# A change to a kernel

A Trainium2 kernel in raw Bass. Each change is traced through the code before it is run; then its result is given, and at the end why.

## The inputs

From the reference program:

~~~python
D_MODEL = 1024
BATCH = 1
SEQ = 512
DEPTH = 1
DN_HEADS = 4
DN_HEAD_DIM = 128
DN_WIDTH = DN_HEADS * DN_HEAD_DIM
DN_CONV = 5
DN_CHUNK = 64
N_DIR = 2
SWA_Q_HEADS = 8
SWA_KV_HEADS = 2
SWA_HEAD_DIM = 64
SWA_WIDTH = SWA_Q_HEADS * SWA_HEAD_DIM
SWA_KV_WIDTH = SWA_KV_HEADS * SWA_HEAD_DIM
WINDOW = 128
BLOCK = 128
ROPE_THETA = 10000.0
EPS = 1e-6
MIX_WIDTH = DN_WIDTH + SWA_WIDTH
SPLITS = (DN_WIDTH, DN_WIDTH, DN_WIDTH, DN_WIDTH, N_DIR * DN_HEADS, N_DIR * DN_HEADS,
          SWA_WIDTH, SWA_KV_WIDTH, SWA_KV_WIDTH, SWA_WIDTH)
IN_WIDTH = 4 * DN_WIDTH + 2 * N_DIR * DN_HEADS + 2 * SWA_WIDTH + 2 * SWA_KV_WIDTH
MIX_WIDTH_2 = D_MODEL
ATT_WIDTH = MIX_WIDTH_2 // 2
GMLP_WIDTH = MIX_WIDTH_2 - ATT_WIDTH
ATT_HEAD_DIM = 64
N_ATT_HEADS = ATT_WIDTH // ATT_HEAD_DIM
N_GMLP_GROUPS = 8
GMLP_GROUP_DIM = GMLP_WIDTH // N_GMLP_GROUPS
CHUNK = 128
Q_BLOCK = 128
D_FF = 2816
CONV_WIDTH = 3
Q_END = ATT_WIDTH
K_END = 2 * ATT_WIDTH
V_END = 3 * ATT_WIDTH
def setup_inputs(seed=0):
    out = dict(first_inputs(seed))
    for name, value in second_inputs(seed + 1).items():
        if name != "x":
            out[name + "_2"] = value
    return out
def setup_inputs(seed=0):
    import zlib
    import numpy as np
    out = dict(_drawn_inputs(seed))
    spreads = {}
    factors = {'norm_w': 3.627,
     'dn_out_norm_w': 5.81,
     'swa_q_norm_w': 8.0,
     'swa_k_norm_w': 8.0,
     'swa_sinks': 8.0,
     'norm_mix_g_2': 3.922,
     'gmlp_norm_g_2': 31.745,
     'norm_ffn_g_2': 13.064,
     'conv_b_2': 27.709,
     'norm_final_g_2': 21.596,
     'b_spatial_2': 4.2,
     'b_forget_2': 3.957}
    for name, (base, spread) in spreads.items():
        noise = np.random.default_rng([zlib.crc32(name.encode()), seed]).standard_normal(out[name].shape)
        drawn = base * np.exp(spread * noise) if base else spread * noise
        out[name] = __import__('jax').numpy.asarray(drawn.astype(out[name].dtype))
    for name, factor in factors.items():
        out[name] = (out[name] * factor).astype(out[name].dtype)
    return out
~~~

## The kernel

This version passes the check below. Parts that the changes do not touch are left out, as marked.

~~~python
import math
import numpy as np
import concourse.bass as bass
from concourse import mybir
F32 = mybir.dt.float32
F32R = mybir.dt.float32r
BF16 = mybir.dt.bfloat16
ALU = mybir.AluOpType
ACT = mybir.ActivationFunctionType
AX = mybir.AxisListType
KB = 1024
BASE = 16512
# ... lines 13 to 106 left out
    def then_inc(self, sem, n):
        return self
# ... lines 109 to 116 left out
    def up(self, key):
        self.n += 1
        assert self.value.setdefault(key, self.n) == self.n, (self.sem.name, key)
        return self.sem
    def at(self, key):
        return self.sem, self.value.get(key, 1)
# ... lines 123 to 125 left out
    def wait_ge(self, sem, value):
        if self.seen.get(sem.name, 0) < value:
            self.seen[sem.name] = value
            self.e.wait_ge(sem, value)
class Ring:
    def __init__(self, emptied, held, at):
        self.emptied, self.held, self.at = emptied, held, at
    def over(self, ids):
        self.ids, self.i = list(ids), 0
    def take(self, key, by, hold=False):
        while self.ids[self.i % len(self.ids)] in self.held:
            self.i += 1
        b = self.ids[self.i % len(self.ids)]
        self.i += 1
        assert key not in self.at, key
        self.at[key] = (b, self.emptied[b])
        self.emptied[b] = by
        if hold:
            self.held.add(b)
    def let_go(self, key):
        self.held.discard(self.at[key][0])
def program(nc, x, xt, wflat, cfd, ppd, prd, wsd, tbd, seld, out):
    psum = [nc.alloc_psum_tensor(f"bank{i}", [128, 512], F32) for i in range(8)]
    def sb(name, shape, dt, kb):
        return nc.alloc_sbuf_tensor_at(name, shape, dt, offset=BASE + int(round(kb * KB)))
    NS = 4
    RAW = [sb(f"raw{i}", [128, 1024], F32, 4 * i) for i in range(NS)]
    WH = [sb(f"wh{i}", [128, 1024], F32R, 16 + 4 * i) for i in range(NS)]
    WL = [sb(f"wl{i}", [128, 1024], F32R, 32 + 4 * i) for i in range(NS)]
    C0 = 48
    CT = sb("consts", [128, NCF], F32, C0)
    PT_ = sb("pparams", [128, NPP], F32, C0 + 12)
    RT = sb("rparams", [128, NPR], F32, C0 + 13.125)
    GAIN = sb("gain", [128, 1024], F32, C0 + 16.25)
    NUb = sb("nub", [128, 128], BF16, C0 + 20.25)
    IDb = sb("idb", [128, 128], BF16, C0 + 20.75)
    M3 = sb("m3", [128, 384], F32, C0 + 21)
    CE = sb("ceps", [128, 2], F32, C0 + 22.5)
    small_at = [C0 + 22.625]
    def small(name, cols, shape=None):
        t = sb(name, shape or [128, cols], F32, small_at[0])
        small_at[0] += ((cols * 4 + 31) // 32 * 32) / KB
        assert small_at[0] <= C0 + 28
        return t
    Z0 = C0 + 28
    def zb(name, shape, dt, kb):
# ... lines 172 to 175 left out
        return sb(name, shape, dt, Z0 + kb)
# ... lines 177 to 180 left out
        a, _ = PP[name]
# ... lines 182 to 202 left out
    QHL = [sb(f"qhl{h}", [128, 512], F32R, 2 * h) for h in range(8)]
    KHH = [zb(f"khh{g}", [128, 512], F32R, 64 + 2 * g) for g in range(2)]
    KLL = [zb(f"kll{g}", [128, 512], F32R, 68 + 2 * g) for g in range(2)]
    BD = small("bd", 64, [128, 4, 16])
# ... lines 207 to 212 stand in the diff
        "beta", "nbeta", "ngc", "gg", "spa", "spb", "gc", "gl", "eg", "egl", "el", "beg"))
    EA = small("ea", 8)
    NSINK = small("nsink", 8)
    SSQ = small("ssq", 40, [128, 4, 10])
    RO = small("ro", 16, [128, 4, 4])
    MX = small("mx", 32, [128, 4, 8])
    DEN = small("den", 32, [128, 4, 8])
    ES = small("es", 32, [128, 4, 8])
    LT = small("lt", 32, [128, 4, 8])
    VSS = small("vss", 32, [128, 4, 8])
    MX2 = small("mx2", 32, [128, 4, 8])
    DN2 = small("dn2", 32, [128, 4, 8])
    SF = small("sf", 12, [128, 4, 3])
# ... lines 226 to 228 left out
        at = dict(zip(("XZ", "DD", "MR", "DT"), at))
# ... lines 230 to 245 left out
    WORK = [work(0, *four_at(zb, 32)), work(1, *four_at(sb, 16)), work(2, *four_at(sb, 32)),
            work(3, (zb, (112, 124)), two_at(zb, 108), two_at(sb, C0 + 16.25), two_at(zb, 104))]
# ... lines 248 to 251 left out
    OT = zb("ot", [128, 512], F32, 129)
    SCAN = [dict(VB=zb("vb0", [128, 512], F32, 68), KB_=zb("kb0", [128, 512], F32, 34), KD=zb("kd0", [128, 512], F32, 36),
                 NW=zb("nw0", [128, 512], F32, 38), VN=zb("vn0", [128, 512], F32, 40), S=zb("s0", [128, 512], F32, 112)),
# ... lines 255 to 260 stand in the diff
    XS2 = zb("xs2", [128, 4, 1024], F32, 48)
    QS = [zb(f"qs{i}", [128, 2, 512], F32R, 48 + 4 * i) for i in range(2)]
    KH2 = [zb(f"kh{i}", [128, 2, 512], F32R, 56 + 4 * i) for i in range(2)]
    KL2 = [zb(f"kl{i}", [128, 2, 512], F32R, 64 + 4 * i) for i in range(2)]
    VV = zb("vv", [128, 4, 8, 128], F32R, 72)
    U2 = zb("u2", [128, 4, 512], F32, 88)
    VG = zb("vg", [128, 4, 512], F32, 96)
# ... lines 268 to 274 left out
    P2 = [zb(f"p2{i}", [128, 512 - 128 * i], F32, (125, 127, 128.5, 129.5)[i]) for i in range(4)]
# ... lines 276 to 300 left out
    const_set = mark("const_set")
    w_hi, w_lo, dense = mark("w_hi"), mark("w_lo"), mark("dense")
    norm_a, norm_v, norm_p = mark("norm_a"), mark("norm_v"), mark("norm_p")
# ... lines 304 to 315 left out
    fg_p, fg_a, fg_v = mark("fg_p"), mark("fg_a"), mark("fg_v")
    fa_p, fa_a, fa_v, fa_g = mark("fa_p"), mark("fa_a"), mark("fa_v"), mark("fa_g")
# ... lines 318 to 341 left out
    BANK = {}
    emptied = [None] * 8
    held = set()
    G, BI = Ring(emptied, held, BANK), Ring(emptied, held, BANK)
    do = lambda *a: ORDER.append(a)
# ... lines 347 to 363 left out
        for _ in range(n):
# ... lines 365 to 413 left out
        for cb in range(4):
# ... lines 415 to 438 left out
    def invert(cb):
        take = lambda key, by, hold=False: BI.take(("inv", cb) + key, by, hold)
# ... lines 441 to 516 left out
        G.ids, G.i = ids, i
# ... lines 518 to 563 left out
    emptied[4], emptied[5], emptied[6], emptied[7] = (swa_a, ("pt", 31)), (swa_v, ("mx", 31)), (swa_a, ("pt", 30)), (swa_v, ("o", 3))
    BI.over(range(8))
    G = BI
# ... lines 567 to 570 left out
    def scan_step(d, r):
# ... lines 572 to 576 left out
        if r:
            BI.take(("qs", d, r), (scan_v, ("o", d, r)))
        if r < 3:
            BI.take(("s", d, r), (scan_v, ("s", d, r)))
        BI.take(("av", d, r), (scan_a, ("o0", d, r)) if o_first(d, r) else (scan_v, ("o0", d, r)))
        do("scan_o", d, r)
# ... lines 583 to 589 left out
    def dn_post(cb):
        do("dn_sq", cb)
# ... lines 592 to 594 left out
    def tok_out(u0, which, ks, n):
        for tb in range(4):
            G.take(("tok", u0, tb), (resid, (u0, tb)), True)
# ... lines 598 to 640 left out
    def out_last(i, u0, src, which, ks):
        for tb in range(4):
            G.take(("tok", u0, tb), (resid, (u0, tb)), True)
# ... lines 644 to 646 left out
        for tb in range(4):
# ... lines 648 to 650 left out
            if tb:
                do("scale", i, tb - 1)
# ... lines 653 to 659 left out
                w_ahead(u0 + 4)
        do("scale", i, 3)
    def late(which, tb):
# ... lines 663 to 669 stand in the diff
    w_ahead(U_V2 + 2)
    do("tok_a", U_V2, 0, "n1", SLOT0, 512)
    late("n1", 2)
# ... lines 673 to 684 left out
    G.take(("ch", U_F), (fg_v, "lf0"))
    do("narrow", "n1")
    do("forget")
# ... lines 688 to 704 left out
    def gm_units():
        for g in range(8):
            if g % 2 == 0:
                G.take(("gm", g), (gm_v, ("m", g + 1)))
            else:
                BANK[("gm", g)] = (BANK[("gm", g - 1)][0], None)
            do("gm", g)
            yield
    FA_S, FA_T, FA_O = (4, 5), 6, 7
    gg = gmlp()
    def qk_units(j):
        for what in range(2):
            u = U_QK2[j] + what
            w_ahead(u + 2)
            G.take(("ch", u), (qk_lo, ("k" if what else "q", j)))
            for part in range(4):
                do("ch_part", u, "n1", part)
                if part == 3:
                    do("qk2", j, what)
# ... lines 724 to 726 left out
    def tok_parts(u0, name):
        for tb in range(4):
            G.take(("tok", u0, tb), (proj, (name, tb)))
        for i in range(4):
            w_ahead(u0 + i + 2)
            for tb in range(4):
                do("tok_b", u0, i, "n1", SLOT0, 512, tb)
                if i == 3:
                    do("gelu", u0, tb)
                yield
    for n, _ in enumerate(in_turn(qk_units(0), qk_units(1))):
        if n == 3:
            G.take("cum_a", (fg_a, "lt"))
            do("cum_a")
        if n == 7:
            G.take("cum_b", (fg_v, "c"))
            do("cum_b")
        if n == 11:
            G.over((0, 1, 2, 3))
        if n == 13:
# ... lines 747 to 752 stand in the diff
    pace.update({16: 2, 17: 1, 18: 2, 19: 1, 20: 1, 21: 1})
    pace.update({n: 1 if n % 3 else 2 for n in range(22, 34)})
    sides = in_turn(tok_parts(U_VG, "vg"), qk_units(2), qk_units(3), tok_parts(U_U2, "u2"))
# ... lines 756 to 761 stand in the diff
            do("fa_t", n - 3)
        if n < 32:
            do("fa_exp", n)
        if 1 <= n < 33:
            do("fa_norm", n - 1)
        if n >= 8 and n % 2 == 0:
            step(gg)
        step(sides, pace.get(n, 0))
# ... lines 770 to 777 stand in the diff
    G.over((2, 3, 6, 7))
    gg = gm_units()
    for i in range(4):
        w_ahead(U_OUT2 + i + 2)
        if i == 1:
            do("fa_split", 3)
# ... lines 784 to 793 left out
    do("gain", 3)
    up_by = lambda u: (ffn_v, ((u - U_UP) // 2, (u - U_UP) % 2, 1))
    w_ahead(U_UP + 1)
    for u in (U_UP, U_UP + 1):
        G.take(("ch", u), up_by(u), True)
# ... lines 799 to 807 left out
    for j in range(1, 22):
        for half in range(2):
            u = U_UP + 2 * j + half
            w_ahead(u + 2)
            G.take(("ch", u), up_by(u))
# ... lines 813 to 818 left out
    for i in range(8):
        G.take(("down", i), None)
    for k in range(18):
# ... lines 822 to 824 left out
        do("down", k)
# ... lines 826 to 829 left out
    for tb in range(4):
        do("down_last", tb)
        do("finish", tb)
    do("end")
    def x_at(X, which, tb, half):
# ... lines 835 to 837 left out
        if slot[half * 4 + 3] == a + 3:
            return X[:, a:a + 4, ts]
        return X[:].rearrange("p (a b) n -> p a b n", b=2)[:, a // 2:d_ // 2 + 1:(d_ - a) // 2, :, ts]
# ... lines 841 to 847 left out
        qb = 3 - n % 4
# ... lines 849 to 853 left out
    def sync_engine(e):
        on = On(e)
# ... lines 856 to 903 left out
        def twice(j):
            if j > 1:
                on.wait_ge(*fa_p.at(("s", 8 * (j - 2) + 7)))
            for mark_, key, X in ((qk_hi, ("k", j, 1), KH2), (qk_lo, ("k", j), KL2)):
                on.wait_ge(*mark_.at(key))
                e.dma_start(X[j % 2][64:128, 0, :].bitcast(F32), X[j % 2][0:64, 0, :].bitcast(F32)).then_inc(s_twice[j % 2], 16)
# ... lines 910 to 915 stand in the diff
            on.wait_ge(*fin_v.at(("out", tb, 1)))
            e.dma_start(ov[:, tb, 512:1024], OUT[:, tb, 512:1024]).then_inc(s_out[1], 16)
        def end():
            on.wait_ge(s_out[0], 64)
            on.wait_ge(s_out[1], 64)
        return dict(begin=begin, load=load, x_again=x_again, b2_load=b2_load, twice=twice, gain=gain, finish=finish, end=end)
    def pool_engine(e):
        on = On(e)
# ... lines 924 to 952 left out
        def inv_mb(cb, d):
# ... lines 954 to 957 left out
            if d:
                both = W["MB"][0][:]
                e.tensor_tensor(both, both, W["MB"][1][:], ALU.add).then_inc(inv_g.up(("mb", cb)), 1)
# ... lines 961 to 966 left out
        def inv_d(cb, lvl):
# ... lines 968 to 972 left out
            e.tensor_tensor(to, blocks(WORK[cb]["DS"][:], s), to.bitcast(F32), ALU.add).then_inc(inv_g.up(("dd", cb, lvl)), 1)
# ... lines 974 to 980 left out
        def inv_x7(cb):
            W = WORK[cb]
            on.wait_ge(*const_set.at("half"))
# ... lines 984 to 990 left out
        def inv_m(cb):
            mp = h3(MP[cb][:, 0, :])
            on.wait_ge(*inv_v.at(("m0", cb)))
            e.tensor_tensor(mp, mp, bc4(cf("ident")), ALU.add).then_inc(inv_g.up(("m", cb)), 1)
# ... lines 995 to 1029 left out
        def fa_norm(n):
            qb, h = 3 - n % 4, n // 4
            p = P2[n % 4][:]
            on.wait_ge(*fa_v.at(("r", n)))
# ... lines 1034 to 1039 left out
        def gm_sq(n):
            on.wait_ge(*proj.at(("vg", n)))
            on.wait_ge(*fg_v.at("lo"))
# ... lines 1043 to 1045 left out
        def gm_gain(tb):
            on.wait_ge(*gm_v.at(("ss", 3)))
            on.wait_ge(s_params, 32)
            e.tensor_tensor(VG[:, tb, :], VG[:, tb, :], pr("gmlp_norm_g_2"), ALU.mult).then_inc(gm_g.up(("gain", tb)), 1)
# ... lines 1050 to 1056 left out
    def scalar_engine(e):
        on = On(e)
        def act(out_, in_, f, up, **k):
            return e.activation(out_, in_, f, **k).then_inc(up, 1)
        def begin():
# ... lines 1062 to 1064 left out
            on.wait_ge(*const_set.at("eps"))
# ... lines 1066 to 1122 left out
        def qexp(j):
            on.wait_ge(*qk_a.at(("ln", j)))
            on.wait_ge(*const_set.at("lnq"))
# ... lines 1126 to 1169 left out
        def tok_end(u0, tb):
# ... lines 1171 to 1174 left out
            if u0 == U_KV:
                on.wait_ge(*norm_v.at(("r", 0, tb)))
# ... lines 1177 to 1188 left out
            on.wait_ge(*norm_v.at(("r", 0, tb)))
            act(dst, p[:, :], f, proj.up((name, tb)), **r)
        def inv_decay(cb, d):
# ... lines 1192 to 1195 left out
            act(ee, ee, ACT.Exp, inv_a.up(("ee", cb, d)), scale=-1.0)
        def inv_m(cb):
            on.wait_ge(*inv_g.at(("m", cb)))
            act(WORK[cb]["MR"][:], MP[cb][:, 0, :], ACT.Copy, inv_a.up(("mr", cb)))
        def inv_x(cb, lvl):
# ... lines 1201 to 1207 left out
            act(blocks(W["FC"][:], s), mixed(W["DD"], s).bitcast(F32), ACT.Copy, inv_a.up(("fc", cb, lvl)))
        def inv_d(cb, lvl):
# ... lines 1210 to 1213 left out
            act(WORK[cb]["DS"][:], psum[b][:, :], ACT.Copy, inv_a.up(("ds", cb, lvl)))
        def swa_e(n):
            qb, h = n // 8, n % 8
            nk = swa_keys(qb)[1]
            on.wait_ge(*swa_v.at(("mx", n)))
            act(PM[n % 2][:, 0:nk], PM[n % 2][:, 0:nk], ACT.Exp, swa_a.up(("p", n)), bias=MX[:, qb, h:h + 1], scale=-1.0,
                accum_out=DEN[:, qb, h:h + 1])
            if h == 7:
                on.wait_ge(*swa_v.at(("es", qb)))
                act(ES[:, qb, :], ES[:, qb, :], ACT.Exp, swa_a.up(("es", qb)))
        def swa_t(n):
            nk = swa_keys(n // 8)[1]
# ... lines 1226 to 1228 left out
            act(PMT[n % 2][:, 0:nk], psum[SWA_T[n % 2]][:, 0:nk], ACT.Copy, swa_a.up(("pt", n)))
        def scan_keys(d, r):
            if r:
# ... lines 1232 to 1234 left out
                act(SCAN[d]["NW"][:], psum[b][:, :], ACT.Copy, scan_a.up(("nw", d, r)), scale=-1.0)
        def scan_vn(d, r):
# ... lines 1237 to 1241 left out
            act(SCAN[d]["VN"][:], psum[b][:, :], ACT.Copy, scan_a.up(("vn", d, r)))
        def scan_o(d, r):
            if o_first(d, r):
# ... lines 1245 to 1247 left out
                act(O[:, chunk(d, r), :], psum[b][:, :], ACT.Copy, scan_a.up(("o0", d, r)))
        def dn_sq(cb):
            on.wait_ge(*scan_v.at(o_last(cb)))
            for h in range(4):
                act(OT[:, h * 128:(h + 1) * 128], O[:, cb, h * 128:(h + 1) * 128], ACT.Square, dn_a.up(("sq", cb, h)),
                    accum_out=RO[:, cb, h:h + 1])
            on.wait_ge(*dn_a.at(("sq", cb, 3)))
            act(RO[:, cb, :], RO[:, cb, :], ACT.Sqrt, dn_a.up(("rms", cb)), bias=eps, scale=1.0 / 128)
        def forget():
            b, _ = BANK[("ch", U_F)]
            on.wait_ge(*dense.at((U_F, 0)))
            act(LG[:], psum[b][32:40, :], ACT.Copy, fg_a.up("low"))
            on.wait_ge(*fg_v.at("abs"))
            act(LG[:], LG[:], ACT.Exp, fg_a.up("exp"), scale=-1.0)
            on.wait_ge(*fg_a.at("exp"))
            act(LG[:], LG[:], ACT.Ln, fg_a.up("ln"), bias=1.0)
        def cum_a():
            b, _ = BANK["cum_a"]
            on.wait_ge(*fg_p.at("lt"))
            act(LT[:].rearrange("p t h -> p (t h)"), psum[b][:, 0:32], ACT.Copy, fg_a.up("lt"))
        def gelu(u0, tb):
            name, X = ("u2", U2) if u0 == U_U2 else ("vg", VG)
# ... lines 1270 to 1273 left out
            act(X[:, tb, :], psum[b][:, :], ACT.Gelu_apprx_tanh, proj.up((name, tb)))
        def qk2(j, what):
            u = U_QK2[j] + what
            b, _ = BANK[("ch", u)]
            on.wait_ge(*dense.at((u, 0)))
            if j > 1:
                on.wait_ge(*fa_p.at(("s", 8 * (j - 2) + 7)))
# ... lines 1281 to 1293 stand in the diff
            on.wait_ge(*fa_p.at(("t", n)))
            if n == 0:
                on.wait_ge(*fg_v.at("sel"))
            elif n % 4 == 0:
                on.wait_ge(*fa_p.at(("o", h - 1)))
            act(pt_at(PTH, qb), pt_from(n), ACT.Copy, fa_a.up(("pt", n)))
        def fa_o_(h):
            lo = slice(0, 64) if h % 2 else slice(64, 128)
            to = slice(64, 128) if h % 2 else slice(0, 64)
            on.wait_ge(*fa_p.at(("o", h)))
            act(ATT[to, h // 2, :], psum[FA_O][lo, :], ACT.Copy, fa_a.up(("o", h)))
        def fa_split(j):
            on.wait_ge(*fa_v.at(("o", 2 * j + 1)))
            on.wait_ge(*dense.at((U_U2 + 3, 3)))
            act(XH[:, j, :], ATT[:, j, :], ACT.Copy, x_hi.up(("m2", j)))
        def gm_root():
            on.wait_ge(*gm_v.at(("ss", 3)))
            act(VSS[:], VSS[:], ACT.Sqrt, gm_a.up("root"), bias=eps, scale=1.0 / 64)
        def up_post(j):
            for half, T_, c in ((0, TA, j), (1, TGG, 22 + j)):
# ... lines 1314 to 1320 left out
                act(T_[j % 2][:], psum[b][:, :], ACT.Identity, ffn_a.up((j, half)), scale=pp("conv_w_2", 88 + c), bias=pp("conv_b_2", c))
            on.wait_ge(*ffn_v.at((j, 1, 1)))
            act(TGG[j % 2][:], TGG[j % 2][:], ACT.Silu, ffn_a.up(("silu", j)))
        def a_prep(k):
# ... lines 1325 to 1329 left out
            act(AH[k % NA][:], AC[:, k, :], ACT.Copy, act_hi.up(k))
        def finish(tb):
            for n in range(2):
                on.wait_ge(*fin_v.at(("h", tb, n)))
                on.wait_ge(*dense.at((U_DOWN - 1, 0)))
                act(OUT[:, tb, n * 512:(n + 1) * 512], H[:, tb, n * 512:(n + 1) * 512], ACT.Square, fin_a.up(("sq", tb, n)),
                    accum_out=SF[:, tb, n:n + 1])
            on.wait_ge(*fin_v.at(("ss", tb)))
            act(SF[:, tb, 2:3], SF[:, tb, 2:3], ACT.Sqrt, fin_a.up(("rms", tb)), bias=eps, scale=1.0 / D)
            if tb == 3:
                on.wait_ge(*fin_g.at("hg"))
                on.wait_ge(*fin_v.at(("r", 3)))
                act(OUT[:, 3, 0:512], HG[:], ACT.Copy, fin_a.up("out"), scale=SF[:, 3, 2:3])
                on.wait_ge(*fin_a.at("out"))
            else:
                on.wait_ge(*fin_v.at(("out", tb, 0)))
            e.dma_start(ov[:, tb, 0:512], OUT[:, tb, 0:512]).then_inc(s_out[0], 16)
# ... lines 1347 to 1353 stand in the diff
        on = On(e)
        def tt(out_, a, b, op, up):
            return e.tensor_tensor(out_, a, b, op).then_inc(up, 1)
        def ts(out_, a, s1, s2, op0, up, *op1):
# ... lines 1358 to 1360 left out
        def begin():
            e.memset(CE[:, 0:1], EPS).then_inc(const_set.up("eps"), 1)
            e.memset(ZERO[:], 0.0).then_inc(const_set.up("zero"), 1)
# ... lines 1364 to 1366 left out
        def scale(i, tb):
            XS, r = (XS1, XS2, XS3)[i], RS[i][:, tb:tb + 1]
            on.wait_ge(*norm_a.at(("rms", i, tb)))
            e.reciprocal(r, r).then_inc(norm_v.up(("r", i, tb)), 1)
            if i == 0:
                return
            on.wait_ge(*norm_v.at(("r", i, tb)))
            on.wait_ge(s_gain, 16 * (i + 1))
            stt(XS[:, tb, :], H[:, tb, :], r, GAIN[:], ALU.mult, ALU.mult, norm_v.up(("xs", i, tb)))
# ... lines 1376 to 1380 left out
        def masks():
            on.wait_ge(s_const, 16)
            on.wait_ge(s_ident, 16)
            ts(NUb[:], cf("SU"), NEG, None, ALU.mult, const_set.up("nu"))
            ts(M3[:, 0:128], cf("SL"), NEG, None, ALU.mult, const_set.up("m3a"))
            e.memset(M3[:, 128:256], 0.0).then_inc(const_set.up("m3b"), 1)
            ts(M3[:, 256:384], cf("SU"), NEG, None, ALU.mult, const_set.up("m3"))
# ... lines 1388 to 1393 stand in the diff
            p = psum[BANK[("ch", U_CH + j)][0]]
            on.wait_ge(*norm_a.at("rb"))
            on.wait_ge(*dense.at((U_CH + j, 0)))
            tt(p[:, :], p[:, :], RB[:], ALU.mult, conv_v.up((j, 0)))
        def conv(j):
# ... lines 1399 to 1401 left out
            for n, i in enumerate((0, 1, 3, 4)):
# ... lines 1403 to 1405 left out
                stt(dst[:, lo:hi], psum[b][:, lo + sh:hi + sh], pp("dn_conv_w", j * 5 + i), dst[:, lo:hi], ALU.mult, ALU.add,
# ... lines 1407 to 1411 left out
        def gate1():
# ... lines 1413 to 1415 left out
            ts(BETA[:], BETA[:], 1.0, None, ALU.add, gate_v.up("b1"))
# ... lines 1417 to 1421 left out
            for d in range(2):
                rb = pr("dn_dt_bias")[:, 4 * d:4 * d + 4].unsqueeze(1).broadcast_to([128, 4, 4])
                tt(SPA[:, d], dl[:, d], rb, ALU.add, gate_v.up(("dl", d)))
# ... lines 1425 to 1430 left out
            tt(SPA[:], SPA[:], SPB[:], ALU.add, gate_v.up("sp"))
# ... lines 1432 to 1449 left out
        def rope_sq(tb):
            on.wait_ge(*rope_g.at(("sq", tb)))
            e.tensor_reduce(SSQ[:, tb, :], (R1, R2)[tb % 2][:].rearrange("p (h d) -> p h d", d=64), AX.X, ALU.add).then_inc(
# ... lines 1453 to 1460 left out
        def rope(tb):
# ... lines 1462 to 1471 left out
            tt(rows[:, tb, 0:2], r1[:, 0:2], r2[:, 0:2], ALU.add, rope_v.up(("ko", tb)))
            qo = rows[:, tb, 2:10].rearrange("p (i g) d -> p g i d", g=2)
            tt(qo, r1[:, 2:10].rearrange("p (g i) d -> p g i d", g=2), r2[:, 2:10].rearrange("p (g i) d -> p g i d", g=2), ALU.add,
# ... lines 1475 to 1551 left out
        def swa_s(n):
            qb, h = n // 8, n % 8
            mx = MX[:, qb, h:h + 1]
            nk = swa_keys(qb)[1]
            at = 0 if qb else 128
            on.wait_ge(*swa_p.at(("s", n)))
            on.wait_ge(*const_set.at("nsink"))
            if n > 1:
                on.wait_ge(*swa_p.at(("t", n - 2)))
            e.tensor_tensor_reduce(PM[n % 2][:, 0:nk], psum[5][:, 0:nk], M3[:, at:at + nk], -0.125, NSINK[:, h:h + 1], ALU.add, ALU.min,
                                   accum_out=mx).then_inc(swa_v.up(("mx", n)), 1)
            if h == 7:
                on.wait_ge(*swa_v.at(("mx", n)))
# ... lines 1565 to 1578 left out
        def scan_o(d, r):
# ... lines 1580 to 1595 left out
            if not o_first(d, r):
# ... lines 1597 to 1599 left out
                tt(o, o, psum[b][:, :], ALU.add, scan_v.up(("o0", d, r)))
            if r:
# ... lines 1602 to 1604 left out
                for h in range(4):
                    stt(hs(o, h), hs(psum[b], h), col(EG, h), hs(o, h), ALU.mult, ALU.add,
# ... lines 1607 to 1617 left out
        def add_h(u0, tb, n, key):
# ... lines 1619 to 1622 left out
            tt(hv, hv, psum[b][:, :], ALU.add, resid.up((u0, tb)))
# ... lines 1624 to 1636 left out
        def fa_const():
            on.wait_ge(*rope_v.at(("qo", 3)))
            e.memset(C3[:], 0.0).then_inc(fg_v.up("c3"), 1)
        def forget():
# ... lines 1641 to 1643 left out
            stt(LF[:], psum[b][0:8, :], pp("b_forget_2", 0, 1, 8), LG[:], ALU.add, ALU.add, fg_v.up("lf0"))
            on.wait_ge(*fg_v.at("lf0"))
            stt(LG[:], LF[:], -1.0, LF[:], ALU.mult, ALU.max, fg_v.up("abs"))
            on.wait_ge(*fg_v.at("abs"))
            ts(LF[:], LF[:], 0.0, None, ALU.min, fg_v.up("neg"))
            on.wait_ge(*fg_v.at("neg"))
            on.wait_ge(*fg_a.at("ln"))
            tt(LF[:], LF[:], LG[:], ALU.subtract, fg_v.up("lf"))
        def cum_b():
            b, _ = BANK["cum_b"]
            hi, mid, lo = C3[0:8, :], C3[32:40, :], C3[64:72, :]
            on.wait_ge(*fg_p.at("c"))
            e.tensor_copy(LF[:], psum[b][0:8, :]).then_inc(fg_v.up("c"), 1)
            on.wait_ge(*fg_v.at("c"))
            e.tensor_copy(hi, LF[:]).then_inc(fg_v.up("hi"), 1)
            on.wait_ge(*fg_v.at("hi"))
            tt(LG[:], LF[:], hi, ALU.subtract, fg_v.up("d1"))
            on.wait_ge(*fg_v.at("d1"))
            e.tensor_copy(mid, LG[:]).then_inc(fg_v.up("mid"), 1)
            on.wait_ge(*fg_v.at("mid"))
            e.tensor_copy(LF[:], mid).then_inc(fg_v.up("mid32"), 1)
            on.wait_ge(*fg_v.at("mid32"))
            tt(LG[:], LG[:], LF[:], ALU.subtract, fg_v.up("d2"))
            on.wait_ge(*fg_v.at("d2"))
            e.tensor_copy(lo, LG[:]).then_inc(fg_v.up("lo"), 1)
            on.wait_ge(s_b2, 48)
            e.tensor_copy(SEL[:].rearrange("p h n -> p (h n)"), SELF[:]).then_inc(fg_v.up("sel"), 1)
        def qk2(j, what):
            b, _ = BANK[("ch", U_QK2[j] + what)]
            top, bot = psum[b][0:64, :], psum[b][64:128, :]
            if j > 1:
                on.wait_ge(*fa_p.at(("s", 8 * (j - 2) + 7)))
# ... lines 1676 to 1681 left out
            else:
                k, l = KH2[j % 2], KL2[j % 2]
                on.wait_ge(*qk_hi.at(("k", j, 0)))
                tt(l[0:64, 0, :], top, k[0:64, 0, :].bitcast(F32), ALU.subtract, qk_lo.up(("k", j, 0)))
                on.wait_ge(*qk_hi.at(("k", j, 1)))
# ... lines 1687 to 1695 stand in the diff
            e.reciprocal(d, d).then_inc(fa_v.up(("r", n)), 1)
        def fa_t(n):
            qb = 3 - n % 4
            on.wait_ge(*fa_a.at(("pt", n)))
            if n % 4 == 0 and n:
                on.wait_ge(*fa_p.at(("o", n // 4 - 1)))
            tt(pt_at(PTL, qb), pt_from(n), pt_at(PTH, qb).bitcast(F32), ALU.subtract, fa_v.up(("pt", n)))
        def fa_o_(h):
            to = slice(64, 128) if h % 2 else slice(0, 64)
            a = ATT[to, h // 2, :]
            on.wait_ge(*fa_a.at(("o", h)))
            tt(a, psum[FA_O][to, :], a, ALU.add, fa_v.up(("o", h)))
        def fa_split(j):
            on.wait_ge(*x_hi.at(("m2", j)))
            tt(XL[:, j, :], ATT[:, j, :], XH[:, j, :].bitcast(F32), ALU.subtract, x_lo.up(("m2", j)))
        def gm_sum(n):
            on.wait_ge(*gm_g.at(("sq", n)))
            e.tensor_reduce(VSS[:, n, :], VSQ[n % 2][:].rearrange("p (g n) -> p g n", g=8), AX.X, ALU.add).then_inc(gm_v.up(("ss", n)), 1)
# ... lines 1714 to 1716 left out
        def gm_norm(tb):
            v8 = VG[:, tb, :].rearrange("p (g n) -> p g n", g=8)
            on.wait_ge(*gm_v.at("r"))
            on.wait_ge(*gm_g.at(("gain", tb)))
            tt(v8, v8, VSS[:, tb, :].unsqueeze(2).broadcast_to([128, 8, 64]), ALU.mult, gm_v.up(("vg", tb)))
        def gm(g):
            b, _ = BANK[("gm", g)]
# ... lines 1724 to 1727 left out
            stt(u, o.rearrange("p (t n) -> p t n", t=4), pp("b_spatial_2", g), u, ALU.add, ALU.mult, gm_v.up(("m", g)))
        def up_post(j):
            for half, T_, c in ((0, TA, j), (1, TGG, 22 + j)):
# ... lines 1731 to 1733 left out
                for i in range(2):
# ... lines 1735 to 1737 left out
                    stt(dst[:, sh:T], psum[b][:, 0:T - sh], pp("conv_w_2", i * 44 + c), dst[:, sh:T], ALU.mult, ALU.add,
# ... lines 1739 to 1744 left out
        def finish(tb):
            for n in range(2):
                b, _ = BANK[("down", 2 * tb + n)]
                hv = H[:, tb, n * 512:(n + 1) * 512]
                on.wait_ge(*dense.at((NU - 1, 2 * tb + n)))
                tt(hv, hv, psum[b][:, :], ALU.add, fin_v.up(("h", tb, n)))
            rr = SF[:, tb, 2:3]
            on.wait_ge(*fin_a.at(("sq", tb, 1)))
            tt(rr, SF[:, tb, 0:1], SF[:, tb, 1:2], ALU.add, fin_v.up(("ss", tb)))
# ... lines 1754 to 1760 left out
        return dict(begin=begin, x_split=x_split, conv_rms=conv_rms, scale=scale, split=split, masks=masks, conv=conv, qexp=qexp, gate1=gate1, gate2=gate2, rope_sq=rope_sq,
                    rope_root=rope_root, rope_scale=rope_scale, rope=rope, rope_t=rope_t, inv_decay=inv_decay, inv_mb=inv_mb, inv_kq=inv_kq, inv_m=inv_m,
                    inv_mt=inv_mt, inv_x=inv_x, inv_d=inv_d, inv_x7=inv_x7, inv_t=inv_t, swa_s=swa_s, swa_o=swa_o,
                    scan_o=scan_o, dn_mul=dn_mul, tok=tok, resid=resid_, fa_const=fa_const, forget=forget, cum_b=cum_b, qk2=qk2, fa_s=fa_s,
                    fa_norm=fa_norm, fa_t=fa_t, fa_o=fa_o_, fa_split=fa_split, gm_sum=gm_sum, gm_rec=gm_rec, gm_norm=gm_norm, gm=gm, up_post=up_post, a_prep=a_prep,
                    finish=finish)
    def tensor_engine(e):
        on = On(e)
        def mm(o, l, r_, start, stop, part=False):
            return e.matmul(o, l, r_, start=start, stop=stop, skip_group_check=part)
        def mm3(o, lh, ll, rh, rl, start, stop):
            mm(o, lh, rh, start, False)
            mm(o, lh, rl, False, False)
            return mm(o, ll, rh, False, stop)
        def tr(o, in_):
            return e.transpose(o, in_, cf("ident")[0:in_.shape[0], 0:in_.shape[0]])
        def bank(key):
            b, before = BANK[key]
            if before:
                on.wait_ge(*before[0].at(before[1]))
            return psum[b]
# ... lines 1782 to 1792 left out
        def rms_row():
            p = bank("rb")
            on.wait_ge(s_ident, 16)
            on.wait_ge(*norm_v.at(("r", 0, 3)))
# ... lines 1797 to 1853 left out
        def begin():
            on.wait_ge(*const_set.at("zero"))
# ... lines 1856 to 1890 left out
        def qsum(j):
# ... lines 1892 to 1894 left out
            mm(p[:, :], cf("ones"), SL8[j][:], True, True).then_inc(qk_p.up(j), 1)
# ... lines 1896 to 1905 left out
        def gate2():
# ... lines 1907 to 1911 left out
            mm(p[:, 32:64], cf("ones"), GG[:].rearrange("p d c h -> p (d c h)"), True, True).then_inc(gate_p.up("sum"), 1)
# ... lines 1913 to 1983 left out
        def swa_s(n):
            qb, h = n // 8, n % 8
            g = h // 4
            k0, nk = swa_keys(qb)
            if n:
                on.wait_ge(*swa_v.at(("mx", n - 1)))
# ... lines 1990 to 1996 left out
        def swa_t(n):
            nk = swa_keys(n // 8)[1]
            p = psum[SWA_T[n % 2]]
            if n > 1:
                on.wait_ge(*swa_a.at(("pt", n - 2)))
            else:
                p = bank(("swa", SWA_T[n]))
            on.wait_ge(*swa_a.at(("p", n)))
            for k in range(nk // 128):
                t = tr(hs(p, k), hs(PM[n % 2], k))
            t.then_inc(swa_p.up(("t", n)), 1)
        def swa_o(n):
            qb, h = n // 8, n % 8
            k0, nk = swa_keys(qb)
            p = psum[7]
            if n == 0:
                p = bank(("swa", 7))
# ... lines 2014 to 2016 left out
            on.wait_ge(*swa_a.at(("pt", n)))
            kn = nk // 128
            values = SV[:].rearrange("p k n -> p (k n)")
            for k in range(kn):
                at = (k0 + k) * 128 + h // 4 * 64
                w = min(128, 512 - at, 512 - h * 64)
                t = mm(p[:, h * 64:h * 64 + w], hs(PMT[n % 2], k), values[:, at:at + w], k == 0, k == kn - 1, True)
            t.then_inc(swa_p.up(("o", n)), 1)
        def scan_keys(d, r):
            if r:
                cb = chunk(d, r)
                p = bank(("nw", d, r))
                on.wait_ge(*scan_g.at(("kb", d, r)))
                on.wait_ge(*inv_v.at(("t", cb, d)))
                for h in range(4):
                    t = mm(hs(p, h), hs(SCAN[d]["KB_"], h), MP[cb][:, d, h * 128:(h + 1) * 128], True, True)
                t.then_inc(scan_p.up(("nw", d, r)), 1)
        def scan_vn(d, r):
            cb = chunk(d, r)
            W = SCAN[d]
            p = bank(("vn", d, r))
# ... lines 2038 to 2042 left out
            for h in range(4):
                t = mm(hs(p, h), MP[cb][:, d, h * 128:(h + 1) * 128], hs(W["VB"], h), True, r == 0)
                if r:
                    t = mm(hs(p, h), hs(W["NW"], h), hs(W["S"], h), False, True)
            t.then_inc(scan_p.up(("vn", d, r)), 1)
        def scan_o(d, r):
# ... lines 2049 to 2051 left out
            if r:
                p = bank(("qs", d, r))
                for h in range(4):
                    t = mm(hs(p, h), QK[:, h, cs], hs(W["S"], h), True, True)
                t.then_inc(scan_p.up(("qs", d, r)), 1)
            if r < 3:
                p = bank(("s", d, r))
                on.wait_ge(*scan_g.at(("kd", d, r)))
                on.wait_ge(*scan_a.at(("vn", d, r)))
                for h in range(4):
                    t = mm(hs(p, h), hs(W["KD"], h), hs(W["VN"], h), True, True)
                t.then_inc(scan_p.up(("s", d, r)), 1)
            p = bank(("av", d, r))
            on.wait_ge(*scan_a.at(("vn", d, r)))
            on.wait_ge(*inv_v.at(("a0", cb, d)))
            for h in range(4):
                t = mm(hs(p, h), AT[cb][:, d, h * 128:(h + 1) * 128], hs(W["VN"], h), True, True)
            t.then_inc(scan_p.up(("av", d, r)), 1)
        def cum_a():
            p = bank("cum_a")
            on.wait_ge(*fg_v.at("lf"))
# ... lines 2073 to 2075 left out
        def cum_b():
            p = bank("cum_b")
            on.wait_ge(*fg_a.at("lt"))
            on.wait_ge(s_b2, 48)
            for tb in range(4):
                n0 = tb * 128
                t = mm(p[0:8, n0:512], LT[:, tb, :], TB[:, 384:896 - n0], tb == 0, True, tb > 0)
            t.then_inc(fg_p.up("c"), 1)
        def fa_s(n):
            qb, h = 3 - n % 4, n // 4
            nk = (qb + 1) * 128
            j, i = h // 2 % 2, h % 2
# ... lines 2088 to 2105 stand in the diff
                on.wait_ge(*fa_v.at(("pt", n - 1)))
            else:
                bank(("fa", FA_T))
            on.wait_ge(*fa_g.at(n))
            for k in range(4 - n % 4):
                t = tr(hs(p, k), hs(P2[n % 4], k))
            t.then_inc(fa_p.up(("t", n)), 1)
        def fa_o_(h):
            p = psum[FA_O]
            if h == 0:
                bank(("fa", FA_O))
                on.wait_ge(*v_lo.at((3, 1)))
            else:
                on.wait_ge(*fa_v.at(("o", h - 1)))
            on.wait_ge(*fa_v.at(("pt", 4 * h + 3)))
            hi, lo = (t_[:].rearrange("p k n -> p (k n)") for t_ in (PTH, PTL))
            for k in range(4):
                c = slice(k * 512, k * 512 + (4 - k) * 128)
                mm(p[:, k * 128:512], VV[:, k, h, :], hi[:, c], k == 0, False, k > 0)
                t = mm(p[:, k * 128:512], VV[:, k, h, :], lo[:, c], False, True, k > 0)
            t.then_inc(fa_p.up(("o", h)), 1)
        def gm(g):
            p = bank(("gm", g))
# ... lines 2129 to 2131 left out
            t = mm(o, WS[:, g, :], VG[:, :, g * 64:(g + 1) * 64], True, True)
            if g % 2:
                t.then_inc(gm_p.up(g), 1)
        def down_mm(k, i):
# ... lines 2136 to 2139 left out
            p = bank(("down", i)) if k == 0 else psum[BANK[("down", i)][0]]
# ... lines 2141 to 2143 left out
        def down(k):
# ... lines 2145 to 2147 left out
        def down_last(tb):
# ... lines 2149 to 2153 left out
                for k in range(18 if tb else 21, 22):
                    t = down_mm(k, 2 * tb + n)
                t.then_inc(dense.up((NU - 1, 2 * tb + n)), 1)
# ... lines 2157 to 2163 stand in the diff
        for name, *a in ORDER:
            if name in steps:
                steps[name](*a)
# ... lines 2167 to 2186 left out
def lay_out(a):
# ... lines 2188 to 2190 left out
        at, w = PP[name]
# ... lines 2192 to 2201 left out
    return dict(x=x, xt=np.ascontiguousarray(x[0].T), wflat=pack_weights(mats), cf=const_tile(), pp=pp, pr=pr, ws=ws,
                tb=tri_big(), sel=sel_tile())
def kernel(**inputs):
# ... lines 2205 to 2213 left out
    program(nc, args["x"], args["xt"], args["wflat"], args["cf"], args["pp"], args["pr"], args["ws"], args["tb"], args["sel"], o)
    r = run_bass_kernel_spmd(nc, [maps], core_ids=[0])
    return r.results[0]["out_0"]
~~~

## The check

Each version is built for the chip and then run in the instruction-level simulator with its race detector on. The run must end, and the outputs must be finite and agree with the reference within bounds. A version can fail by a data race, a semaphore race, a deadlock, NaN or inf, wrong values, a read of memory that it has not written, or a refusal by the build. The simulator fills memory that was never written with NaN and refuses most reads of bytes that still belong to an earlier tile.

## Change 1, to the kernel above

~~~diff
--- before.py
+++ after.py
@@ -207,6 +207,7 @@
     SS = [small(f"ss{i}", 4) for i in range(3)]
     RS = [small(f"rs{i}", 4) for i in range(3)]
     LNQ = small("lnq", 1)
+    BIG = small("big", 1)
     HALF = small("half", 128)
     g4 = lambda name: small(name, 32, [128, 2, 4, 4])
     BETA, NBETA, NGC, GG, SPA, SPB, GC, GL, EG, EGL, EL, BEG = (g4(n) for n in (
@@ -255,6 +256,7 @@
             dict(VB=zb("vb1", [128, 512], F32, 70), KB_=zb("kb1", [128, 512], F32, 44), KD=zb("kd1", [128, 512], F32, 46),
                  NW=zb("nw1", [128, 512], F32, 64), VN=zb("vn1", [128, 512], F32, 66), S=zb("s1", [128, 512], F32, 124))]
     WS = sb("ws", [128, 8, 128], F32, C0 + 3)
+    CB = sb("cb", [128, 2, 512], F32, C0 + 16.25)
     TB = sb("tb", [128, 896], F32, C0 + 7)
     SEL = sb("sel", [96, 8, 128], BF16, C0 + 7)
     C3 = sb("c3", [96, 512], BF16, C0 + 10.5)
@@ -663,7 +665,6 @@
         split(which, tb, 0)
         split(which, tb, 1)
     out_last(1, U_OUT + 4, "m1", "n1", SLOTM)
-    do("gain", 2)
     do("fa_const")
     for tb in range(4):
         G.take(("tok", U_V2, tb), (v_lo, (tb, 1)), True)
@@ -747,6 +748,8 @@
             for b in FA_S + (FA_T, FA_O):
                 BANK[("fa", b)] = (b, emptied[b])
             assert BANK[("ch", U_QK2[1] + 1)][0] not in FA_S + (FA_T, FA_O)
+            G.take(("cb", 0), (fa_a, ("cb", 0)))
+            do("fa_cb", 0)
             do("fa_s", 0)
     pace = {n: 2 for n in range(7)}
     pace.update({7: 4, 8: 1, 9: 2, 10: 1, 11: 1, 12: 1})
@@ -756,6 +759,9 @@
     for n in range(36):
         if 0 < n < 32:
             do("fa_s", n)
+        if n % 4 == 1 and n < 29:
+            G.take(("cb", n // 4 + 1), (fa_a, ("cb", n // 4 + 1)))
+            do("fa_cb", n // 4 + 1)
         if n > 6 and n % 4 == 3:
             do("fa_o", n // 4 - 1)
         if 3 <= n < 35:
@@ -770,8 +776,9 @@
         if n > 33:
             do("fa_split", n - 34)
     assert not step(sides) and not step(gg)
+    do("gain", 2)
     do("fa_split", 2)
-    emptied[4], emptied[5], emptied[6], emptied[7] = (fa_a, ("p", 30)), (fa_a, ("p", 31)), (fa_v, ("pt", 31)), (fa_v, ("o", 7))
+    emptied[4], emptied[5], emptied[6], emptied[7] = (fa_v, ("mx", 30)), (fa_v, ("mx", 31)), (fa_v, ("pt", 31)), (fa_v, ("o", 7))
     G.over((4, 5, 0, 1))
     for tb in range(4):
         G.take(("tok", U_OUT2, tb), (resid, (U_OUT2, tb)), True)
@@ -910,6 +917,8 @@
                 e.dma_start(X[j % 2][0:64, 1, :].bitcast(F32), X[j % 2][64:128, 1, :].bitcast(F32)).then_inc(s_twice[j % 2], 16)
         def gain(i):
             on.wait_ge(*norm_v.at(("xs", i - 1, 3)))
+            if i == 2:
+                on.wait_ge(*fa_v.at(("mx", 31)))
             on.wait_ge(s_gain, 16 * i)
             load_gain(("norm_ffn_g_2", "norm_final_g_2")[i - 2])
         def finish(tb):
@@ -1281,13 +1290,18 @@
             X, name = ((QS, "q"), (KH2, "k"))[what]
             for i, half in ((0, slice(0, 64)), (1, slice(64, 128))):
                 act(X[j % 2][half, i, :], psum[b][half, :], ACT.Copy, qk_hi.up((name, j, i)), scale=1.0 if what else 0.125)
+        def fa_cb(h):
+            b, _ = BANK[("cb", h)]
+            on.wait_ge(*fa_p.at(("cb", h)))
+            if h > 1:
+                on.wait_ge(*fa_v.at(("mx", 4 * h - 5)))
+            else:
+                on.wait_ge(*norm_v.at(("xs", 1, 3)))
+            act(CB[:, h % 2, :], psum[b][:, :], ACT.Copy, fa_a.up(("cb", h)))
         def fa_exp(n):
             qb, h = 3 - n % 4, n // 4
-            nk = (qb + 1) * 128
             on.wait_ge(*fa_v.at(("mx", n)))
-            if n > 3:
-                on.wait_ge(*fa_p.at(("t", n - 4)))
-            act(P2[n % 4][:], psum[FA_S[n % 2]][:, 0:nk], ACT.Exp, fa_a.up(("p", n)), bias=MX2[:, qb, h:h + 1],
+            act(P2[n % 4][:], P2[n % 4][:], ACT.Exp, fa_a.up(("p", n)), bias=MX2[:, qb, h:h + 1], scale=-1.0,
                 accum_out=DN2[:, qb, h:h + 1])
         def fa_t(n):
             qb, h = 3 - n % 4, n // 4
@@ -1347,7 +1361,7 @@
         return dict(begin=begin, x_split=x_split, rms_row=rms_row, prep=prep, prep_half=prep_half, stat=stat, split=split, conv=conv, silu=silu, square=square, qsum=qsum, qexp=qexp, to_tok=to_tok,
                     gate1=gate1, gate2=gate2, rope_root=rope_root, rope_t=rope_t, tok=tok, tok_end=tok_end, inv_decay=inv_decay, inv_m=inv_m,
                     inv_x=inv_x, inv_d=inv_d, swa_e=swa_e, swa_t=swa_t, scan_keys=scan_keys, scan_v=scan_vn, scan_o=scan_o,
-                    dn_sq=dn_sq, forget=forget, cum_a=cum_a, gelu=gelu, qk2=qk2, fa_exp=fa_exp, fa_t=fa_t, fa_o=fa_o_, fa_split=fa_split,
+                    dn_sq=dn_sq, forget=forget, cum_a=cum_a, gelu=gelu, qk2=qk2, fa_cb=fa_cb, fa_exp=fa_exp, fa_t=fa_t, fa_o=fa_o_, fa_split=fa_split,
                     gm_root=gm_root, up_post=up_post,
                     a_prep=a_prep, finish=finish)
     def vector_engine(e):
@@ -1388,6 +1402,7 @@
             e.tensor_copy(IDb[:], cf("ident")).then_inc(const_set.up("id"), 1)
             ts(HALF[:], cf("ident"), 0.5, None, ALU.mult, const_set.up("half"))
             e.memset(LNQ[:], -0.5 * math.log(128.0)).then_inc(const_set.up("lnq"), 1)
+            e.memset(BIG[:], 3e38).then_inc(const_set.up("big"), 1)
             on.wait_ge(s_params, 32)
             ts(NSINK[:], pr("swa_sinks"), -1.0, None, ALU.mult, const_set.up("nsink"))
         def conv_rms(j):
@@ -1687,9 +1702,14 @@
                 tt(l[64:128, 1, :], bot, k[64:128, 1, :].bitcast(F32), ALU.subtract, qk_lo.up(("k", j)))
         def fa_s(n):
             qb, h = 3 - n % 4, n // 4
+            nk = (qb + 1) * 128
+            on.wait_ge(*const_set.at("big"))
+            on.wait_ge(*fa_a.at(("cb", h)))
+            if n > 3:
+                on.wait_ge(*fa_p.at(("t", n - 4)))
             on.wait_ge(*fa_p.at(("s", n)))
-            e.tensor_reduce(MX2[:, qb, h:h + 1], psum[FA_S[n % 2]][:, 0:(qb + 1) * 128], AX.X, ALU.max, negate=True).then_inc(
-                fa_v.up(("mx", n)), 1)
+            e.tensor_tensor_reduce(P2[n % 4][:], psum[FA_S[n % 2]][:, 0:nk], CB[:, h % 2, 0:nk], -1.0, BIG[:], ALU.add, ALU.min,
+                                   accum_out=MX2[:, qb, h:h + 1]).then_inc(fa_v.up(("mx", n)), 1)
         def fa_norm(n):
             d = DN2[:, 3 - n % 4, n // 4:n // 4 + 1]
             on.wait_ge(*fa_a.at(("p", n)))
@@ -2088,18 +2108,20 @@
             p = psum[FA_S[n % 2]]
             if n < 2:
                 bank(("fa", FA_S[n]))
-                on.wait_ge(*fg_v.at("sel"))
                 on.wait_ge(*const_set.at("id"))
             else:
-                on.wait_ge(*fa_a.at(("p", n - 2)))
+                on.wait_ge(*fa_v.at(("mx", n - 2)))
             on.wait_ge(*qk_lo.at(("q", h // 2)))
             on.wait_ge(*qk_lo.at(("k", h // 2)))
             on.wait_ge(s_twice[j], 64 * (h // 4 + 1))
             q = QS[j][:, i, qb * 128:(qb + 1) * 128]
             mm(p[:, 0:nk], q, KH2[j][:, i, 0:nk], True, False)
-            mm(p[:, 0:nk], q, KL2[j][:, i, 0:nk], False, False)
-            mm(p[:, 0:nk], SEL[:, h, :], C3[:, 0:nk], False, True)
+            mm(p[:, 0:nk], q, KL2[j][:, i, 0:nk], False, True)
             mm(p[:, nk - 128:nk], IDb[:], NUb[:], False, True, True).then_inc(fa_p.up(("s", n)), 1)
+        def fa_cb(h):
+            p = bank(("cb", h))
+            on.wait_ge(*fg_v.at("sel"))
+            mm(p[:, :], SEL[:, h, :], C3[:, :], True, True).then_inc(fa_p.up(("cb", h)), 1)
         def fa_t(n):
             p = psum[FA_T]
             if n:
@@ -2157,7 +2179,7 @@
         return dict(begin=begin, split=split, ch=ch, narrow=narrow, ch_part=ch_part, tok=tok, tok_first=tok_first, tok_a=tok_a, tok_b=tok_b, last0=last0, last=last, pair=pair, qsum=qsum, to_tok=to_tok,
                     gate2=gate2, rope_t=rope_t, inv_decay=inv_decay, inv_kq=inv_kq, inv_mt=inv_mt, inv_x=inv_x, rms_row=rms_row,
                     inv_d=inv_d, inv_x7=inv_x7, inv_t=inv_t, swa_s=swa_s, swa_t=swa_t, swa_o=swa_o, scan_keys=scan_keys, scan_v=scan_vn,
-                    scan_o=scan_o, cum_a=cum_a, cum_b=cum_b, fa_s=fa_s, fa_t=fa_t, fa_o=fa_o_, gm=gm, down=down, down_last=down_last)
+                    scan_o=scan_o, cum_a=cum_a, cum_b=cum_b, fa_cb=fa_cb, fa_s=fa_s, fa_t=fa_t, fa_o=fa_o_, gm=gm, down=down, down_last=down_last)
     engines = (tensor_engine, scalar_engine, vector_engine, pool_engine, sync_engine)
     def run(engine, e):
         steps = engine(e)
~~~

### Trace

1. Hunks in order.
- `BIG = small("big", 1)`: one more fp32 column in the small area.
- `CB` [128, 2, 512] F32 at `C0 + 16.25`: 4 KiB, the exact bytes of `GAIN`.
- `do("gain", 2)` leaves its place before `fa_const`.
- At n == 13 of the first qk loop: `G.take(("cb", 0), ...)` and `do("fa_cb", 0)`.
- In the 36-trip loop: at n = 1, 5, ..., 25, a take of `("cb", n // 4 + 1)` and `fa_cb`.
- `do("gain", 2)` comes back after the loop; `emptied[4]`, `emptied[5]` become `(fa_v, ("mx", 30/31))`.
- Sync `gain(2)` also waits for `fa_v` `("mx", 31)`.
- ACT: new `fa_cb` copies a bank to `CB`; `fa_exp` works in place on `P2` with `scale=-1.0`.
- ACT and PE tables; `BIG` memset, DVE `fa_s` by `tensor_tensor_reduce`, PE `fa_s` without the SEL matmul, new PE `fa_cb`.

2. Small area. It starts at `C0 + 22.625` and ends at `C0 + 28`: 5504 bytes. Printed tensors: BD 256, SS and RS 192, LNQ 32, BIG 32, HALF 512, twelve `g4` 1536, EA 32, NSINK 32, SSQ 160, RO 64, seven of 128 = 896, SF 64. The sum is 3808. Some lines nearby are left out, but 1696 bytes remain, with BIG's 32 already in the sum.

3. `CB` over `GAIN`. Is GAIN still read when CB is first written? Its reader is `stt(XS..., GAIN[:])` in DVE `scale`; ACT `fa_cb` for h = 0, 1 waits for `norm_v` `("xs", 1, 3)`, the last of pass 1. The reload for pass 2 is now `gain(2)`, behind `("mx", 31)`, the last read of CB. Scale 2 waits for `s_gain` 48, which only that load supplies; `gain(2)` itself waits for 32. This order holds.

4. CB slots. h = 2 reuses slot 0 and waits for `mx` 4*2-5 = 3, head 0's last read. h = 3 waits for `mx` 7. h = 7 waits for `mx` 23, which ends head 5. DVE waits for `fa_a` `("cb", h)` before reading. Closed by these lines.

5. Sign of the new score. In `swa_s`, the same instruction has scale -0.125, mask `M3` = NEG times a triangle, reduction min, then Exp with scale -1. `NUb` is also NEG times a triangle and is added to a score, so NEG is an ordinary additive mask. For `swa_s` to mask properly, the scale must apply to the sum. Then `fa_s` writes -(s + CB), min gives -max, and `exp(-out + MX2)` is exp(s - max). The value agrees with the old form. BIG = 3e38 is finite in fp32 and only seeds the min.

6. P2 reuse. DVE now writes `P2[n % 4]` and carries the removed ACT wait `fa_p` `("t", n - 4)`. ACT waits for `mx` n before its in-place Exp. PE `fa_s(n)` now reuses its score bank after `mx` n-2, whose DVE instruction is the only reader left of that bank. The `sel` wait moved to PE `fa_cb`, where SEL and C3 are now read. One tensor input is PSUM, the other SBUF, so the limit of one PSUM tensor input that the Trainium skill's PSUM page gives for VectorE is kept.

7. Ring bank for cb 0. `G.over((0, 1, 2, 3))` at n == 11 sets `i = 0`. `in_turn` is left out. If it ran the generators one after another, `qk_units(1)` with what = 1 is taken at n = 12. That fits the assertion at n == 13 that its bank is outside 4 to 7. That take gets bank 0 and sets i = 1. The n == 13 take gives cb 0 bank 1 and i = 2. Its `before` is an event of some earlier user. Later parts of the open `ch` unit use bank 0, untouched by cb 0.

8. First trip of the main loop, n = 0. `step(sides, pace.get(0))` is 2 steps. The first enters `tok_parts(U_VG, "vg")`, which takes four banks before its first yield:
`for tb in range(4): G.take(("tok", u0, tb), (proj, (name, tb)))`.
From i = 2: tb 0 gets bank 2, tb 1 bank 3, tb 2 bank 0, tb 3 bank 1. All four ring banks now have `emptied` = `(proj, ("vg", tb))`. Two `tok_b` with i = 0 have been ordered.

9. Trip n = 1. `do("fa_s", 1)`, then n % 4 == 1 gives `G.take(("cb", 1), ...)`. The ring index is 6, so bank 2, with `before = (proj, ("vg", 0))`. `do("fa_cb", 1)` is put in ORDER at once, before this trip's `step(sides, 2)`.

10. When does `proj` `("vg", 0)` rise? Only in ACT `gelu(U_VG, 0)`, ordered when `i == 3`, tb 0: the 13th yield of `tok_parts`. Pace gives 2 per trip for n = 0 to 6, so the 13th step falls in n = 6 and the 16th in n = 7. The gelu reads a bank that accumulates through `tok_b(u0, 3, ..., tb)`, work of PE. Its wait line is left out, but the result cannot exist before those matmuls.

11. Does PE stop at trip 1? PE `fa_cb(1)` begins `p = bank(("cb", h))`, and `bank` does `on.wait_ge(*before[0].at(before[1]))`. Each engine runs its steps in ORDER. PE therefore waits for `("vg", 0)`, while `tok_b(U_VG, 3, ...)` for tb 0 stands behind that wait on PE's own stream. The TensorE page of the Trainium skill lets only LDWEIGHTS be pulled ahead, with MATMULs in program order; a matmul behind the stopped wait cannot supply the increment.

12. Could the starting index or the order of `in_turn` save it? Any index gives a ring bank, and all four belong to vg with a future event. A round-robin `in_turn` would make `qk_units(2)` take such a bank on the second step, which would stop the passing kernel too, so the generators run one after another. Could a banks-held skip lead elsewhere? `take` skips only to other ids in (0, 1, 2, 3). Could `at` yield an already reached value? `up` records each key at its own count, and vg 0's count is that of the later gelu.

13. Other cb takes. n = 5 (cb 2) also falls inside the open vg group, which ends in n = 7. From n = 22, `tok_parts(U_U2, "u2")` likewise owns four banks, so n = 25 (cb 7) repeats the pattern. Trips 9, 13, 17 and 21 are outside the token groups.

14. Weighing. The small area, CB sharing, signs and P2 waits close. The cycle PE `fa_cb(1)` → ACT `gelu(U_VG, 0)` → PE `tok_b(U_VG, 3, ..., 0)` depends on no timing and is met at trip 1. The forecast is a deadlock, with the PE stream stopped at the bank wait of cb 1.

Verdict before the run: it deadlocks (chance of passing: 3 in 100).

### Result

The version deadlocked.

~~~text
DeadlockException: Deadlock detected!
simulate(): machine quiescent with 65 timeline(s) still parked — deadlock:
  core 0 I-1374: parked on SemWait { wait: SyncWait { sync_type: semaphore, id: 173, ant_name: Some("fa_p"), wait_mode: sem_ge_imm, wait_value: Some(4), wait_reg: None }, receive_overhead_ns: 8 }
  core 0 I-2852: parked on SemWait { wait: SyncWait { sync_type: semaphore, id: 173, ant_name: Some("fa_p"), wait_mode: sem_ge_imm, wait_value: Some(5), wait_reg: None }, receive_overhead_ns: 7 }
  core 0 I-3767: parked on SemWait { wait: SyncWait { sync_type: semaphore, id: 175, ant_name: Some("fa_v"), wait_mode: sem_ge_imm, wait_value: Some(5), wait_reg: None }, receive_overhead_ns: 35 }
[cut]
~~~

## Trying a fix

Steps 8 to 12 found this. PE completes `cb` 0, `s` 0 and `s` 1, so `fa_p` stays at 3. ACT `fa_cb(1)` needs `fa_p` 4, DVE `fa_s(2)` needs 5, and Pool `fa_norm(1)` needs `fa_v` 5. PE's own bank wait on `proj` lies in the cut part. A repair needs a bank outside the ring.

~~~diff
--- before.py
+++ after.py
@@ -761,5 +761,5 @@
             do("fa_s", n)
         if n % 4 == 1 and n < 29:
-            G.take(("cb", n // 4 + 1), (fa_a, ("cb", n // 4 + 1)))
+            BANK[("cb", n // 4 + 1)] = (FA_O, emptied[FA_O] if n == 1 else (fa_a, ("cb", 1)) if n == 5 else (fa_v, ("o", n // 4 - 2)))
             do("fa_cb", n // 4 + 1)
         if n > 6 and n % 4 == 3:
@@ -2140,4 +2140,5 @@
             else:
                 on.wait_ge(*fa_v.at(("o", h - 1)))
+            on.wait_ge(*fa_a.at(("cb", min(h + 2, 7))))
             on.wait_ge(*fa_v.at(("pt", 4 * h + 3)))
             hi, lo = (t_[:].rearrange("p k n -> p (k n)") for t_ in (PTH, PTL))
~~~

Bank 7 is idle at each later `cb`. Heads 1 and 2 precede `fa_o(0)` at trip 7; head c from 3 on comes two trips after `fa_o(c - 3)` and waits for its `("o", c - 3)`. `fa_o(h)` waits for the copy of `cb` h + 2, ordered two trips before. Every new wait points backwards, and trips 5 and 25 are cured too. The risk is bank 7's earlier user, likely finished by then, or a hidden race around `P2` or `CB`. Chance of passing: 87 in 100.

The patched version passed the check.

The run confirms that the patch cures the deadlock on this check; it was not run on a chip. Heads 1 to 7 move to `FA_O`, and `cb` 0 keeps its ring bank. What is given up is overlap between these copies and `fa_o`.

Two statements are too strong. A ring bank taken before the vg group opened would serve cb 1. By `min(h + 2, 7)`, `fa_o(6)` and `fa_o(7)` wait for cb 7. That bank 7's earlier user is finished is a guess at left-out lines.

## Why change 1 failed

The rule is in the code: `bank` waits in PE's own ORDER, so an inherited event must not need PE's later steps. Before the change, the SEL matmul went into the score bank in `FA_S` and took no ring bank inside an open token group.

A chip would hang too (not run). The Trainium skill's page on debugging hangs lists unsatisfiable semaphore waits as a cause, and its TensorE page keeps matmuls in program order.

The trace in hindsight. The trace's forecast was right. Steps 8 to 11 decided it, and they hold. Steps 7 and 12 inferred the order of the left-out `in_turn`, and step 10 left ACT's gelu wait unseen. The message, stopped at cb 1 with s 1 done, agrees with both. Step 5's reading of scale and sign is settled for the simulator by the patched version, which keeps that instruction. Step 13's further traps, cb 2 and cb 7, were not reached in the failing run; the patched version does not have them, since only cb 0 still uses the ring.

To carry over. When a change takes a PSUM bank from a ring inside an interleaved issue loop, check that the inherited "emptied" event does not depend, even through another engine, on work placed after the wait on the waiting engine's own stream, above all while a multi-bank group taken at once is still open.
